# A change to a kernel

A Trainium2 kernel in raw Bass. Each change is traced through the code before it is run; then its result is given, and at the end why.

## The inputs

From the reference program:

~~~python
D_MODEL = 1024
BATCH = 1
SEQ = 256
DEPTH = 1
DEC_BATCH = 8
DEC_SEQ = 16
PAST_LEN = 128
CHUNK = 64
D_RNN = D_MODEL
N_LRU_BLOCKS = 16
LRU_BLOCK = D_RNN // N_LRU_BLOCKS
CONV_WIDTH = 4
LRU_C = 8.0
MLP_CHUNK = 128
N_MLP_GROUPS = 4
MLP_GROUP_DIM = D_MODEL // 8
D_MLP = N_MLP_GROUPS * MLP_GROUP_DIM
SPLITS = (D_RNN, 2 * D_RNN, 2 * D_RNN + D_MLP, 2 * D_RNN + 2 * D_MLP, 2 * D_RNN + 2 * D_MLP + D_MODEL)
N_IN = 2 * D_RNN + 2 * D_MLP + 2 * D_MODEL
N_EXPERTS = 32
TOP_K = 4
D_EXPERT = D_MODEL
SWIGLU_LIMIT = 7.0
SWIGLU_ALPHA = 1.702
MOE_BLOCK = 128
RMS_EPS = 1e-6
LN_EPS = 1e-5
kernel_name = "hawk_gmlp_moe_streaming_step"
_drawn_inputs = setup_inputs
def setup_inputs(seed: int = 0) -> dict:
    key = jax.random.key(seed)
    ks = iter(jax.random.split(key, 40))
    def nrm(shape, scale):
        return jax.random.normal(next(ks), shape, jnp.float32) * scale
    u_a = jax.random.uniform(next(ks), (DEPTH, D_RNN), jnp.float32, minval=0.9, maxval=0.999)
    return {
        "x_prompt": nrm((BATCH, SEQ, D_MODEL), 1.0),
        "x_sample": nrm((DEC_BATCH, DEC_SEQ, D_MODEL), 1.0),
        "state_conv": nrm((DEPTH, DEC_BATCH, CONV_WIDTH - 1, D_RNN), 1.0),
        "state_h": nrm((DEPTH, DEC_BATCH, D_RNN), 0.5),
        "norm1_g": 1.0 + nrm((DEPTH, D_MODEL), 0.02),
        "w_in": nrm((DEPTH, D_MODEL, N_IN), D_MODEL ** -0.5),
        "conv_w": nrm((DEPTH, CONV_WIDTH, D_RNN), CONV_WIDTH ** -0.5),
        "conv_b": nrm((DEPTH, D_RNN), 0.01),
        "w_rg": nrm((DEPTH, N_LRU_BLOCKS, LRU_BLOCK, LRU_BLOCK), LRU_BLOCK ** -0.5),
        "b_rg": nrm((DEPTH, D_RNN), 0.01),
        "w_ig": nrm((DEPTH, N_LRU_BLOCKS, LRU_BLOCK, LRU_BLOCK), LRU_BLOCK ** -0.5),
        "b_ig": nrm((DEPTH, D_RNN), 0.01),
        "lru_lambda": jnp.log(u_a) - jnp.log1p(-u_a),
        "ln_v_g": 1.0 + nrm((DEPTH, D_MLP), 0.02),
        "ln_v_b": nrm((DEPTH, D_MLP), 0.01),
        "w_s": nrm((DEPTH, N_MLP_GROUPS, MLP_CHUNK, MLP_CHUNK), MLP_CHUNK ** -0.5),
        "b_s": 1.0 + nrm((DEPTH, N_MLP_GROUPS, MLP_CHUNK), 0.1),
        "w_proj_a": nrm((DEPTH, D_RNN, D_MODEL), D_RNN ** -0.5),
        "w_proj_b": nrm((DEPTH, D_MLP, D_MODEL), D_MLP ** -0.5),
        "w_out": nrm((DEPTH, D_MODEL, D_MODEL), D_MODEL ** -0.5),
        "norm2_g": 1.0 + nrm((DEPTH, D_MODEL), 0.02),
        "w_router": nrm((DEPTH, D_MODEL, N_EXPERTS), D_MODEL ** -0.5),
        "b_router": nrm((DEPTH, N_EXPERTS), 0.01),
        "w_gate_up": nrm((DEPTH, N_EXPERTS, D_MODEL, 2 * D_EXPERT), D_MODEL ** -0.5),
        "b_gate_up": nrm((DEPTH, N_EXPERTS, 2 * D_EXPERT), 0.01),
        "w_down": nrm((DEPTH, N_EXPERTS, D_EXPERT, D_MODEL), D_EXPERT ** -0.5),
        "b_down": nrm((DEPTH, N_EXPERTS, D_MODEL), 0.01),
        "final_norm_g": 1.0 + nrm((D_MODEL,), 0.02),
    }
def setup_inputs(seed=0):
    import zlib
    import numpy as np
    out = dict(_drawn_inputs(seed))
    spreads = {}
    factors = {'b_rg': 23.801,
     'b_ig': 15.854,
     'ln_v_g': 2.831,
     'ln_v_b': 4.607,
     'b_gate_up': 8.0,
     'b_down': 8.0,
     'final_norm_g': 9.685}
    for name, (base, spread) in spreads.items():
        noise = np.random.default_rng([zlib.crc32(name.encode()), seed]).standard_normal(out[name].shape)
        drawn = base * np.exp(spread * noise) if base else spread * noise
        out[name] = __import__('jax').numpy.asarray(drawn.astype(out[name].dtype))
    for name, factor in factors.items():
        out[name] = (out[name] * factor).astype(out[name].dtype)
    return out
~~~

## The kernel

This version passes the check below. Parts that the changes do not touch are left out, as marked.

~~~python
from contextlib import ExitStack
import concourse.bass as bass
from concourse import mybir
ALU = mybir.AluOpType
ACT = mybir.ActivationFunctionType
F32 = mybir.dt.float32
F32R = mybir.dt.float32r
BF16 = mybir.dt.bfloat16
I32 = mybir.dt.int32
U32 = mybir.dt.uint32
AX_X = mybir.AxisListType.X
P = 128
D = 1024
CB = D // P
# ... lines 15 to 17 left out
TT = T // P
# ... lines 19 to 26 left out
RMS_EPS, LN_EPS = 1e-6, 1e-5
KB = 4
UC = 512
MIX_RING = 2
MIX_SPLIT = 3
SLOTS = 64
RING_AT = (65536, 73728, 81920, 90112, 155648, 163840, 49152, 57344, 0, 8192, 16384, 24576, 32768, 40960, 139264, 147456)
RINGS = len(RING_AT)
# ... lines 35 to 39 left out
WO_U = PA_U + 4
MIX_U = WO_U + 4
EXP_U = 12
WIDE_RANKS, SOLO_RANK, HALF_RANK = ((2, NE - 1), (3, NE - 2)), 4, NE - 3
PAIR_RANKS = [(r, r + 1) for r in range(5, HALF_RANK - 1, 2)]
PAIR, SOLO, HALF, WIDE = ((64, 0), (64, 1)), ((128, 0),), ((64, 0), (64, 0)), ((96, 0), (32, 1))
UNITS = ([((0, 1), PAIR)] + [(r, PAIR) for r in PAIR_RANKS[0:3]] + [(r, WIDE) for r in WIDE_RANKS] + [(r, PAIR) for r in PAIR_RANKS[3:5]]
         + [((SOLO_RANK,), SOLO)] + [(r, PAIR) for r in PAIR_RANKS[5:10]] + [((HALF_RANK,), HALF)] + [(r, PAIR) for r in PAIR_RANKS[10:12]])
NU = len(UNITS)
# ... lines 49 to 52 left out
LOADS = [EXP_U * sum(len(r) for r, _ in UNITS[:i_]) for i_ in range(NU + 1)]
# ... lines 54 to 57 left out
TABLE_ROWS = {1: (0, 5), 2: (10, 15), 3: (20,)}
LAST_ORDER = ((0, 0), (1, 0), (2, 0), (0, 1), (1, 1), (2, 1))
OVER_GROUP = 8
OVER_GROUPS = -(-(T * TOPK // (SLOTS + 1)) // OVER_GROUP)
OVER_N = OVER_GROUP * OVER_GROUPS + 1
COMBINE_BANKS = (4, 6, 4)
def landings(place):
    if place % 2 == 0:
        return place // RINGS + 1
    return sum(1 for f in FINE for q in range(PLACES[f], min(PLACES[f + 1], place + 1)) if q >= 0 and q % RINGS == place % RINGS)
def strips(shape):
    w = NE if shape is WIDE else SLOTS
    owner = [x for width, x in shape for _ in range(width // w)]
    return [(w * i, w, x) for i, x in enumerate(owner)]
# ... lines 72 to 82 left out
):
    base = (nc.sbuf_base + 31) // 32 * 32
    with ExitStack() as ctx:
        def at(name, offset, shape, dt=F32):
            return nc.alloc_sbuf_tensor_at(name, shape, dt, offset=base + offset)
        def sem(name):
            return ctx.enter_context(nc.semaphore(name))
        split = at("split", 0, [P, MIX_SPLIT, 2, KB, UC], F32R)
# ... lines 91 to 93 left out
        wexp = [w[:, 2 * D * i:2 * D * i + 2 * D] for w in wtwo for i in range(2)]
# ... lines 95 to 106 left out
        xt = at("xt", 102400, [P, CB, P])
# ... lines 108 to 115 left out
        act_t = at("act_t", 176128, [P, CB, P])
        gate_a = at("gate_a", 151552, [P, CB, T])
        xs = at("xs", 151552, [P, TT, D])
        scale = at("scale", 139264, [P, TT, P])
# ... lines 120 to 136 left out
        pick = at("pick", 186880, [P, TT, P])
# ... lines 138 to 149 left out
        fnb = at("fnb", 205824, [P, D])
        rows = at("rows", 209920, [ROWS, P])
        ident = at("ident", 210432, [P, P])
# ... lines 153 to 163 left out
        ones_b = at("ones_b", 101504, [P, P], BF16)
        onehot = at("onehot", 101760, [P, NE])
        zero_b = at("zero_b", 98944, [P, UC], BF16)
# ... lines 167 to 186 left out
        groups = at("groups", 189184, [1, OVER_GROUPS])
        group_n = at("group_n", 189216, [1, 1])
        over_v = at("over_v", 188416, [1, 3 * NE])
# ... lines 190 to 195 stand in the diff
        rt = small[:, 192:256]
        n2c = small[:, 256:264]
        n2p = small[:, 264:272]
        ps = ctx.enter_context(nc.psum_tensor("ps", [P, 8, 512], F32))
        x_loaded, rows_loaded = [sem(f"x_loaded{t}") for t in range(TT)], sem("rows_loaded")
        state_loaded, lruw_loaded, ws_loaded, ln_loaded = sem("state_loaded"), sem("lruw_loaded"), sem("ws_loaded"), sem("ln_loaded")
        late_loaded, y_loaded, bias_loaded = sem("late_loaded"), sem("y_loaded"), sem("bias_loaded")
# ... lines 203 to 209 stand in the diff
        zeroed = sem("zeroed")
        squared, rstd_in, rstd_out, scale_ready = sem("squared"), sem("rstd_in"), sem("rstd_out"), sem("scale_ready")
# ... lines 212 to 238 left out
        gathered, xt_ready, tg_ready, pick_tg_ready, out_ready, combined, y_added, gcol_ready = (
            sem("gathered"), sem("xt_ready"), sem("tg_ready"), sem("pick_tg_ready"), sem("out_ready"), sem("combined"),
            sem("y_added"), sem("gcol_ready"))
        wexp_used, gu_mm, clipped, up_clipped, silu_done, act_ready, act_turned, act_t_high, act_t_low = (
# ... lines 243 to 249 stand in the diff
        sq3, r3_in, r3_out, out_final, stored = (
            sem("sq3"), sem("r3_in"), sem("r3_out"), [sem(f"out_final{t}") for t in range(TT)], sem("stored"))
        def halves(w):
# ... lines 253 to 271 left out
        def exp_two(e, m):
            if m < CB // 2:
                return wgu_two[bass.ds(e, 1), m].rearrange("o p n -> (o p) n")
            return wdn_two[bass.ds(e, 1), m - CB // 2].rearrange("o p n -> (o p) n")
# ... lines 276 to 283 left out
        def _(sp):
# ... lines 285 to 339 left out
            def load_pass(unit, later, ids, ring, last=False):
                for n in range(0, EXP_U * len(ids), 2):
                    m, x, slot = n // 2 // len(ids), n // 2 % len(ids), (unit + n) % RINGS
                    sp.wait_ge(wexp_used, later + (unit + n - ring(n) + 2))
                    if last and m == CB // 2 - 1:
                        sp.dma_start(wexp[slot][:], exp_two(ids[x], m)[:, 0:2 * D]).then_inc(exp_landed[slot], 16)
                        if x == len(ids) - 1:
                            for z in range(len(ids)):
                                sp.dma_start(wexp[slot + 1 - 2 * (x - z)][:], exp_two(ids[z], m)[:, 2 * D:4 * D]).then_inc(last_gate_up, 16)
                        continue
                    if last and m == EXP_U // 2 - 1:
                        sp.dma_start(wexp[slot][:], exp_two(ids[x], m)[:, 0:2 * D]).then_inc(exp_landed[slot], 16)
                        continue
                    sp.dma_start(wtwo[slot // 2][:], exp_two(ids[x], m)).then_inc(exp_landed[slot], 16)
# ... lines 354 to 367 left out
            for it in range(OVER_AT + 1, LAST):
                if it in FINE:
                    load_fine(LOADS[it], PLACES[it], later, ranked(it))
                else:
# ... lines 372 to 381 stand in the diff
            for c in range(2):
                sp.wait_ge(out_final[2], c + 1)
                sp.dma_start(y_sample.rearrange("b s d -> (b s) d")[:, UC * c:UC * c + UC], y[:, 2, UC * c:UC * c + UC]).then_inc(stored, 16)
            sp.wait_ge(stored, 9 * 16)
        @block.gpsimd
        def _(pool):
            step = [0]
            def link(ins):
                step[0] += 1
                ins.then_inc(pool_step, 1)
                pool.wait_ge(pool_step, step[0])
            link(pool.memset(ident[:], 0.0))
            pool.affine_select(out=ident[:], in_=ident[:], compare_op=ALU.not_equal, fill=1.0, base=0,
                               pattern=[[-1, P]], channel_multiplier=1).then_inc(const_ready, 1)
            pool.memset(lruw[:], 0.0).then_inc(zeroed, 1)
            pool.memset(ws_raw[:, 1], 0.0).then_inc(zeroed, 1)
            pool.memset(xpad[:, :, 0:CW - 1], 0.0).then_inc(const_ready, 1)
# ... lines 399 to 449 left out
            def picks(it, shape):
                pool.wait_ge(column_ready, it)
                pool.sem_inc(column_seen, 1)
                for t in range(TT):
                    s0 = 0
# ... lines 455 to 477 left out
            def prepare(it, unit):
                ranks, shape = UNITS[unit]
                ids = [pool.value_load(order_i[0:1, r:r + 1], min_val=0, max_val=NE - 1) for r in ranks]
# ... lines 481 to 507 left out
        def _(act):
# ... lines 509 to 589 left out
            def square(k, t):
# ... lines 591 to 594 left out
                act.activation(squares[:, UC * (n % 2):UC * (n % 2) + UC], y[:, t, UC * k:UC * k + UC], ACT.Square,
                               accum_out=rt[:, 48 + n:49 + n]).then_inc(sq2, 1)
            def evacuate_turned(k, t):
                act.wait_ge(y_turned, TT * k + t + 1)
                act.activation(yt[:, 4 * k:4 * k + 4, t * P:(t + 1) * P],
                               ps[:, 4 + t, :].rearrange("p (c t) -> p c t", t=P), ACT.Copy).then_inc(yt_ready, 1)
            def normalise(t):
                act.activation(xn2[:, t, :], y[:, t, :], ACT.Copy, scale=rt[:, 8 + t:9 + t]).then_inc(xn2_ready, 1)
# ... lines 603 to 608 left out
            square(1, 1)
            act.wait_ge(r2_in, 1)
            act.activation(rt[:, 8:10], rt[:, 4:6], ACT.Sqrt).then_inc(r2_out, 1)
            evacuate_turned(1, 1)
            act.wait_ge(quarters_mm, 1)
            act.activation(logits_q[:], ps[:, 3, 0:T], ACT.Copy).then_inc(quarters_ready, 1)
            act.wait_ge(unit_used, MIX_U)
            act.wait_ge(r2_out, 1)
            normalise(0)
            square(1, 2)
            normalise(1)
            act.wait_ge(r2_in, 2)
            act.activation(rt[:, 10:11], rt[:, 6:7], ACT.Sqrt).then_inc(r2_out, 1)
            act.wait_ge(r2_out, 2)
            normalise(2)
            act.preload_act_table(ACT.Exp)
            act.wait_ge(top_ready, TT)
# ... lines 626 to 628 left out
            def evacuate_tokens(it, halves_, gain):
                for k in halves_:
                    act.wait_ge(gathered, it * 2 + (k + 1))
                    for c in range(4):
# ... lines 633 to 648 stand in the diff
                    for c in range(2):
                        act.wait_ge(last_mm, c + 1)
                        act.activation(out_h[:, UC * c:UC * c + UC], ps[:, 6 + c, :], ACT.Copy, scale=gate_now[:, 0:1]).then_inc(last_high, 1)
                    return
                act.wait_ge(wexp_used, used + EXP_U * loads)
                act.activation(out_h[:], ps[:, 6:8, :].rearrange("p a b -> p (a b)"), ACT.Copy, scale=gate_now[:, 0:1]).then_inc(out_high, 1)
            act.wait_ge(stored, 5 * 16)
            act.wait_ge(n2p_loaded, 16)
            act.wait_ge(gathered, 2)
# ... lines 658 to 674 left out
            for i, (t, c) in enumerate(LAST_ORDER):
# ... lines 676 to 678 left out
                if n >= 2:
                    act.wait_ge(sq3, n - 1)
                act.activation(squares3[:, n % 2], ps[:, 2 * t + c, :], ACT.Square,
                               accum_out=rt[:, 32 + TT * c + t:33 + TT * c + t]).then_inc(sq3, 1)
# ... lines 683 to 688 stand in the diff
            def link(ins):
                step[0] += 1
                ins.then_inc(dve_step, 1)
                dve.wait_ge(dve_step, step[0])
            def low(n):
                dve.wait_ge(high_done, n + 1)
                dve.tensor_tensor(split_l[:, n % MIX_SPLIT], raw[:, n % MIX_RING],
                                  split_h[:, n % MIX_SPLIT].bitcast(F32), ALU.subtract).then_inc(low_done, 1)
            def token_scale(t):
                dve.wait_ge(rstd_out, t + 1)
                dve.tensor_scalar(scale[:, t, :], ident[:], st8[:, 8 + t:9 + t], None, ALU.mult).then_inc(scale_ready, 1)
            dve.wait_ge(const_ready, 1)
            for t in range(TT):
# ... lines 702 to 705 left out
                if t == 1:
                    dve.wait_ge(rows_turned, 1)
                    link(dve.tensor_copy(cols[:], ps[:, 7, T:T + N2_R]))
                    dve.tensor_copy(n2c, ps[:, 7, T + N2_R:T + ROWS]).then_inc(rows_copied, 1)
            def low_part(j):
                dve.wait_ge(high_done, 1)
                dve.tensor_tensor(split_l[:, 0, j], raw[:, 0, j], split_h[:, 0, j].bitcast(F32),
                                  ALU.subtract).then_inc(low_first if j < KB - 1 else low_done, 1)
# ... lines 714 to 742 left out
            def lru(hf):
                cs = slice(4 * hf, 4 * hf + 4)
# ... lines 745 to 764 left out
            def lru_split(hf):
                cs = slice(4 * hf, 4 * hf + 4)
# ... lines 767 to 863 left out
            def add_mix(k, t):
                wait_part(dve, wo_mm, TT, k, t, WO_U + 2 * k + 1)
                dve.tensor_tensor(y[:, t, UC * k:UC * k + UC], y[:, t, UC * k:UC * k + UC], ps[:, 4 * (1 - k) + t, :],
                                  ALU.add).then_inc(y_ready, 1)
            def mean_square(ts, squared_parts, done):
# ... lines 869 to 872 left out
                dve.reciprocal(rt[:, 4 + n:4 + m], rt[:, 4 + n:4 + m]).then_inc(r2_in, 1)
            def top_four(t):
                dve.wait_ge(r2_out, 1 if t < 2 else 2)
                dve.wait_ge(logits_mm, t + 1)
                link(dve.scalar_tensor_tensor(out=lg[:, t], in0=ps[:, LOGIT_BANKS[t], 0:NE], scalar=rt[:, 8 + t:9 + t], in1=brb[:],
                                              op0=ALU.mult, op1=ALU.add))
                link(dve.max(mx[:, t, :], lg[:, t, :]))
                link(dve.memset(mx[:, t, TOPK:8], 3.0e38))
                link(dve.match_replace(lgr[:, t], mx[:, t, :], lg[:, t], -3.0e38))
                dve.tensor_tensor(mask[:, t], lg[:, t], lgr[:, t], ALU.not_equal).then_inc(mask_ready, 1)
                dve.tensor_scalar(rt[:, 16 + t:17 + t], mx[:, t, 0:1], -1.0, None, ALU.mult).then_inc(top_ready, 1)
# ... lines 884 to 891 left out
            dve.tensor_tensor(wr[:], wr[:], n2c.unsqueeze(2).broadcast_to([P, CB, NE]), ALU.mult).then_inc(wr_ready, 1)
            dve.wait_ge(late_loaded, 4 * 16)
            link(dve.tensor_copy(bdn_hl[:], bdn[:]))
            link(dve.tensor_tensor(bdn_hl[NE:2 * NE, :], bdn[NE:2 * NE, :], bdn_hl[NE:2 * NE, :].bitcast(F32), ALU.subtract))
            add_mix(1, 0)
            add_mix(1, 1)
            mean_square(slice(0, 2), TT + 2, 1)
            top_four(0)
            top_four(1)
            add_mix(1, 2)
            def positions(t):
                dve.wait_ge(pos_mm, t + 1)
                dve.wait_ge(mask_ready, t + 1)
                link(dve.scalar_tensor_tensor(out=pos_q[:, t], in0=mask[:, t], scalar=FAR, in1=ps[:, POS_BANKS[t], P:P + NE],
                                              op0=ALU.mult, op1=ALU.add))
                return dve.tensor_tensor(pick[:, t].rearrange("p (x s) -> p x s", x=2), iota_p[:, 0:SLOTS].unsqueeze(1).broadcast_to([P, 2, SLOTS]),
                                         pos_q[:, t, 0:2].unsqueeze(2).broadcast_to([P, 2, SLOTS]), ALU.is_equal)
            dve.wait_ge(const_ready, 6)
            positions(0).then_inc(pick_early, 1)
            positions(1).then_inc(pick_early, 1)
            for half in range(2):
                dve.wait_ge(y_turned, 2 * TT)
                dve.tensor_copy(yt[:, 4 + 2 * half:6 + 2 * half, 2 * P:3 * P],
                                ps[:, 6, 256 * half:256 * half + 256].rearrange("p (c t) -> p c t", t=P)).then_inc(yt_ready, 1)
            mean_square(slice(2, 3), 2 * TT, 2)
            top_four(2)
            positions(2).then_inc(pick_ready, 1)
            dve.wait_ge(stored, 5 * 16)
            dve.wait_ge(gathered, 1)
            for c in range(4):
                i_ = dve.tensor_scalar(xt[:, c, :], ps[:, 2, c * P:(c + 1) * P], n2c[:, c:c + 1], None, ALU.mult)
            i_.then_inc(xt_first, 1)
            dve.wait_ge(pos_mm, TT + 1)
            dve.tensor_copy(cnt[:], ps[:, COUNT_BANK, P:P + NE])
            dve.wait_ge(top_exp, 1)
            link(dve.tensor_tensor(ex[:], ex[:], mask[:], ALU.mult))
            link(dve.tensor_reduce(rt[:, 20:20 + TT], ex[:], AX_X, ALU.add))
            link(dve.reciprocal(rt[:, 24:24 + TT], rt[:, 20:20 + TT]))
            link(dve.tensor_tensor(gat[:], ex[:], rt[:, 24:24 + TT].unsqueeze(2).broadcast_to([P, TT, NE]), ALU.mult))
            dve.tensor_scalar(gtab[:, :, :, 0], gat[:], 1.0 / ALPHA, None, ALU.mult).then_inc(gtab_ready, 1)
            dve.tensor_copy(gat3[:], gat[:].unsqueeze(2).broadcast_to([P, TT, 3, NE])).then_inc(gat3_ready, 1)
            def token_gates(it, split, first=False):
# ... lines 934 to 940 left out
                dve.tensor_copy(tg[split:P, 0:1], ps[split:P, b, 2:3]).then_inc(tg_ready, 1)
# ... lines 942 to 946 left out
            dve.tensor_tensor(gat_t[2 * NE:3 * NE, :], ps[2 * NE:3 * NE, 6, 0:T], gat_t[2 * NE:3 * NE, :].bitcast(F32),
                              ALU.subtract).then_inc(gat_ready, 1)
# ... lines 949 to 996 left out
            def add_to_tokens(it, t):
                dve.wait_ge(combined, it * TT + (t + 1))
                b = COMBINE_BANKS[t]
                dve.tensor_tensor(y[:, t, :], y[:, t, :], ps[:, b:b + 2, :].rearrange("p a b -> p (a b)"), ALU.add).then_inc(y_added, 1)
# ... lines 1001 to 1006 stand in the diff
                for j in range(1 if half else 2):
                    if j == 0 and not half:
# ... lines 1009 to 1012 left out
                    dve.tensor_scalar(u1[:, j], ps[:, 2 + j, :], LIMIT, -LIMIT, ALU.min, ALU.max).then_inc(up_clipped, n)
                    dve.wait_ge(up_clipped, it * 2 + (j + 1))
                    dve.wait_ge(silu_done, it * 2 + (j + 1))
                    dve.scalar_tensor_tensor(out=u1[:, j], in0=u1[:, j], scalar=1.0, in1=g1[:, j],
                                             op0=ALU.add, op1=ALU.mult).then_inc(act_ready, n)
                dve.wait_ge(act_turned, it * 2 + 2)
                if half:
                    dve.nop().then_inc(act_t_low, 1)
                else:
                    dve.tensor_copy(act_t[:, 4:8, :].rearrange("p c s -> p (c s)"), ps[:, 1, :]).then_inc(act_t_low, 1)
# ... lines 1023 to 1025 left out
                if not split:
                    dve.wait_ge(gate_ready, it + 1)
                    for c in range(2):
                        dve.wait_ge(last_high, c + 1)
                        dve.scalar_tensor_tensor(out=out_l[:, UC * c:UC * c + UC], in0=ps[:, 6 + c, :], scalar=gate_now[:, 0:1],
                                                 in1=out_h[:, UC * c:UC * c + UC].bitcast(F32), op0=ALU.mult, op1=ALU.subtract).then_inc(last_low, 1)
# ... lines 1032 to 1035 left out
                dve.scalar_tensor_tensor(out=out_l[:], in0=ps[:, 6:8, :].rearrange("p a b -> p (a b)"), scalar=gate_now[:, 0:1],
                                         in1=out_h[:].bitcast(F32), op0=ALU.mult, op1=ALU.subtract).then_inc(out_ready, 1)
# ... lines 1038 to 1042 left out
            with dve.Fori(0, OVER_GROUPS) as a:
                with dve.If(a < groups_on):
                    for b in range(OVER_GROUP):
                        experts_pass(a * OVER_GROUP + (OVER_AT + b), a * (OVER_GROUP * EXP_U) + (LOADS[OVER_AT] + b * EXP_U), 1, split_of(OVER_AT))
                dve.nop()
            for it in range(OVER_AT, NU):
# ... lines 1049 to 1072 stand in the diff
        @block.tensor
        def _(pe):
            def three(out, a_h, a_l, b_h, b_l, start, stop):
# ... lines 1076 to 1078 left out
            pe.wait_ge(const_ready, 1)
# ... lines 1080 to 1087 left out
            pe.transpose(ps[:, 7, T:T + ROWS], rows[:], ident[0:ROWS, 0:ROWS]).then_inc(rows_turned, 1)
# ... lines 1089 to 1166 left out
            pe.wait_ge(const_ready, 4)
# ... lines 1168 to 1188 left out
            def mix_tokens(k, h, t, js=range(KB)):
                n = WO_U + 2 * k + h
                pe.wait_ge(low_done, n + 1)
                pe.wait_ge(mrg_ready, 4 * (h + 1))
                for j in js:
                    ts_ = slice(t * P, (t + 1) * P)
                    i_ = three(ps[:, 4 * (1 - k) + t, :], mrg_h[:, KB * h + j, ts_], mrg_l[:, KB * h + j, ts_],
                               split_h[:, n % MIX_SPLIT, j, :], split_l[:, n % MIX_SPLIT, j, :],
                               h == 0 and j == 0, h == 1 and j == KB - 1)
                if js[-1] == KB - 1:
                    if t == TT - 1:
                        i_.then_inc(unit_used, 1)
                    elif h:
                        i_.then_inc(wo_mm, 1)
            def turn_tokens(k, t):
# ... lines 1204 to 1230 left out
            mix_tokens(1, 1, 1)
            turn_tokens(1, 0)
            mix_tokens(1, 0, 2, range(0, 2))
            turn_tokens(1, 1)
            mix_tokens(1, 0, 2, range(2, 4))
            pe.wait_ge(yt_ready, TT + 2)
            router_strips(1, 2).then_inc(quarters_mm, 1)
            mix_tokens(1, 1, 2, range(0, 2))
            pe.wait_ge(quarters_ready, 1)
            pe.wait_ge(const_ready, 5)
            for t in range(TT):
                i_ = pe.matmul(ps[:, LOGIT_BANKS[t], 0:NE], logits_q[:, t * P:(t + 1) * P], onehot[:], start=True, stop=t < 2)
                if t < 2:
                    i_.then_inc(logits_mm, 1)
            mix_tokens(1, 1, 2, range(2, 4))
            def count_before(s_):
                pe.wait_ge(mask_ready, s_ + 1)
                for t in range(s_, TT):
                    i_ = pe.matmul(ps[:, POS_BANKS[t], P:P + NE], tri[:] if s_ == t else ones_b[:], mask[:, s_, :], start=s_ == 0, stop=s_ == t)
                    if t == s_:
                        i_.then_inc(pos_mm, 1)
            def first_tokens(t, cs):
                pe.wait_ge(xn2_ready, t + 1)
                if t < 2:
                    pe.wait_ge(pick_early, t + 1)
                else:
                    pe.wait_ge(pick_ready, 1)
                for c in cs:
                    i_ = pe.matmul(ps[:, 2 + c // 4, c % 4 * P:(c % 4 + 1) * P], xn2[:, t, c * P:(c + 1) * P], pick[:, t],
                                   start=False, stop=t == TT - 1 and c % 4 == 3)
                    if t == TT - 1 and c % 4 == 3:
                        i_.then_inc(gathered, 1)
            count_before(0)
            count_before(1)
            turn_tokens(1, 2)
            pe.wait_ge(const_ready, 6)
            for b in (2, 3):
                pe.matmul(ps[:, b, :], ones_b[:], zero_b[:], start=True, stop=False)
            first_tokens(0, range(0, 3))
            for c in range(4):
                if c % 2 == 0:
                    pe.wait_ge(yt_ready, TT + 3 + c // 2)
                i_ = pe.matmul(ps[:, LOGIT_BANKS[2], 0:NE], yt[:, 4 + c, 2 * P:3 * P], wr[:, 4 + c, :], start=False, stop=c == 3)
            i_.then_inc(logits_mm, 1)
            first_tokens(0, range(3, 8))
            first_tokens(1, range(0, 1))
            count_before(2)
            first_tokens(1, range(1, 8))
            first_tokens(2, range(0, 8))
            for t in range(TT):
                i_ = pe.matmul(ps[:, COUNT_BANK, P:P + NE], ones_b[:], mask[:, t, :], start=t == 0, stop=t == TT - 1)
            i_.then_inc(pos_mm, 1)
            def gather(it, fine):
                pe.wait_ge(pick_ready, it + 1)
                for c in range(CB):
                    for t in range(TT):
                        if fine:
                            rows_ = xn2[:, t, c * P:(c + 1) * P]
# ... lines 1289 to 1291 left out
                    if c % 4 == 3:
                        i_.then_inc(gathered, 1)
# ... lines 1294 to 1309 left out
            def add_up(it, first, tiles):
                if first:
                    pe.wait_ge(gat_ready, 1)
                else:
                    pe.wait_ge(out_ready, it)
                    pe.wait_ge(pick_tg_ready, it)
                    pe.wait_ge(y_added, it * TT)
                for t in tiles:
                    if t == 2:
                        pe.wait_ge(y_added, it * TT + 1)
# ... lines 1320 to 1323 left out
            def turn(it, j, fine, n=1):
                pe.wait_ge(act_ready, it * 2 + (j + 1))
                for c in range(4):
                    if fine:
                        rows_ = u1[:, j, 2 * P * (c // 2):2 * P * (c // 2 + 1)].rearrange("p (q k) -> p k q", k=2)[:, c % 2, :]
                    else:
                        rows_ = u1[:, j].rearrange("p (q k) -> p k q", k=4)[:, c, :]
# ... lines 1331 to 1337 stand in the diff
                def landed(k):
                    for x in range(experts):
                        slot, count = place(k, x) % RINGS, 16 * landings(place(k, x))
                        pe.wait_ge(exp_landed[slot], later * 16 + count if later is not None and slot in OVER_SLOTS else count)
                half = shape is HALF
                if first:
                    pe.wait_ge(xt_first, 1)
# ... lines 1345 to 1358 stand in the diff
                            at_ = UC * (b + n) if half else UC * b
                            i_ = pe.matmul(ps[s0:s0 + w, b, :], xt[:, k, s0:s0 + w],
                                           wexp[place(k, x) % RINGS][:, at_:at_ + UC], start=k == 0, stop=k == CB - 1)
                            if k == CB - 1 and b == 2 and (n == 0 if half else n == len(strips(shape)) - 1):
# ... lines 1363 to 1369 stand in the diff
                        for b in (0, 2) if half else range(4):
                            if half:
                                pe.matmul(ps[:, b, :], sel[:], bias_hl[:, UC * b:UC * b + UC], start=False, stop=False)
                                i_ = pe.matmul(ps[:, b, :], sel_up[:], bias_hl[:, UC * b + UC:UC * b + 2 * UC], start=False, stop=False)
# ... lines 1374 to 1382 left out
                    if k == 1:
                        add_up(it, first, (0, 1))
                    if k == 3:
                        add_up(it, first, (2,))
# ... lines 1387 to 1430 stand in the diff
                    elif m % 2 == 1 and not last:
                        i_.then_inc(wexp_used, 2 * experts)
            for it in range(OVER_AT):
                experts_pass(it, LOADS[it], None, len(UNITS[it][0]), UNITS[it][1], it == 0, False, it in FINE, it + 1 in FINE)
# ... lines 1435 to 1445 left out
            pe.wait_ge(y_added, done * TT)
            for t, c in LAST_ORDER:
# ... lines 1448 to 1450 left out
                pe.matmul(o, pick_tg[:, t * P:(t + 1) * P], out_l[:, UC * c:UC * c + UC], start=False, stop=True).then_inc(last_combined, 1)
# ... lines 1452 to 1467 left out
    for i, (shape, dtype) in enumerate(_OUTS):
# ... lines 1469 to 1473 left out
~~~

## The check

Each version is built for the chip and then run in the instruction-level simulator with its race detector on. The run must end, and the outputs must be finite and agree with the reference within bounds. A version can fail by a data race, a semaphore race, a deadlock, NaN or inf, wrong values, a read of memory that it has not written, or a refusal by the build. The simulator fills memory that was never written with NaN and refuses most reads of bytes that still belong to an earlier tile.

## Change 1, to the kernel above

~~~diff
--- before.py
+++ after.py
@@ -190,6 +190,9 @@
         xn2 = at("xn2", 126976, [P, TT, D])
         squares = at("squares", 201728, [P, D])
         squares3 = at("squares3", 126976, [P, 2, UC])
+        y_h = at("y_h", 126976, [P, TT, D], F32R)
+        y_l = at("y_l", 189440, [P, TT, D], F32R)
+        ident_r = at("ident_r", 210432, [P, P], F32R)
         lam8 = small[:, 128:152]
         bn = small[:, 152:170].rearrange("p (t k) -> p t k", k=6)
         bnm = small[:, 170:176].rearrange("p (t k) -> p t k", k=2)
@@ -203,7 +206,7 @@
         fnb_loaded, n2p_loaded = sem("fnb_loaded"), sem("n2p_loaded")
         mix_landed = [sem(f"mix_landed{i}") for i in range(MIX_RING)]
         exp_landed = [sem(f"exp_landed{i}") for i in range(RINGS)]
-        last_landed = [[sem(f"last_landed{k}{x}") for x in range(2)] for k in range(2)]
+        last_landed = [[sem(f"last_landed{c}{x}") for x in range(2)] for c in range(2)]
         last_gate_up = sem("last_gate_up")
         high_done, low_done, unit_used = sem("high_done"), sem("low_done"), sem("unit_used")
         const_ready, pool_step, dve_step = sem("const_ready"), sem("pool_step"), sem("dve_step")
@@ -243,7 +246,7 @@
             sem("wexp_used"), sem("gu_mm"), sem("clipped"), sem("up_clipped"), sem("silu_done"), sem("act_ready"),
             sem("act_turned"), sem("act_t_high"), sem("act_t_low"))
         out_high, gate_ready = sem("out_high"), sem("gate_ready")
-        r3_mean = sem("r3_mean")
+        y_split, gained = sem("y_split"), sem("gained")
         pick_early, xt_first, gates_first = sem("pick_early"), sem("xt_first"), sem("gates_first")
         last_mm, last_high, last_low, last_combined = (
             sem("last_mm"), sem("last_high"), sem("last_low"), sem("last_combined"))
@@ -372,10 +375,10 @@
                     load_pass(LOADS[it], later, ranked(it), lambda n: RINGS)
             ids = ranked(LAST)
             load_pass(LOADS[LAST], later, ids, lambda n: RINGS, True)
-            for k in range(2):
+            for c in range(2):
                 for x in range(len(ids)):
-                    sp.dma_start(wexp[(LOADS[NU] - 2 * len(ids) + 2 * x + 1) % RINGS][:, D * k:D * k + D],
-                                 exp_two(ids[x], EXP_U // 2 - 1)[:, D * (2 + k):D * (3 + k)]).then_inc(last_landed[k][x], 16)
+                    sp.dma_start(wexp[(LOADS[NU] - 2 * len(ids) + 2 * x + 1) % RINGS].rearrange("p (k n) -> p k n", n=D)[:, :, UC * c:UC * c + UC],
+                                 exp_two(ids[x], EXP_U // 2 - 1).rearrange("p (k n) -> p k n", n=D)[:, 2:4, UC * c:UC * c + UC]).then_inc(last_landed[c][x], 16)
             for t in range(2):
                 sp.wait_ge(out_final[t], 1)
                 sp.dma_start(y_prompt[:, t * P:(t + 1) * P, :].rearrange("o p d -> (o p) d"), y[:, t, :]).then_inc(stored, 16)
@@ -633,16 +636,22 @@
                         i_ = act.activation(xt[:, 4 * k + c, :], ps[:, 4 + k, c * P:(c + 1) * P], ACT.Copy, scale=gain[:, 4 * k + c:4 * k + c + 1])
                     i_.then_inc(xt_ready, 1)
             def experts_pass(it, used, loads, last, half=False, gain=n2p):
-                for j in range(1 if half else 2):
+                def activate(j):
                     act.wait_ge(clipped, it * 2 + (j + 1))
                     act.activation(g1[:, j], g1[:, j], ACT.Silu, scale=ALPHA).then_inc(silu_done, 2 if half else 1)
+                def keep_turned():
+                    act.wait_ge(act_turned, it * 2 + 1)
+                    act.activation(act_t[:, 0:4, :].rearrange("p c s -> p (c s)"), ps[:, 0, :], ACT.Copy).then_inc(act_t_high, 1)
+                activate(0)
                 if last:
+                    keep_turned()
+                    activate(1)
                     act.preload_act_table(ACT.Sqrt)
                 else:
+                    if not half:
+                        activate(1)
                     evacuate_tokens(it + 1, (0,), gain)
-                act.wait_ge(act_turned, it * 2 + 1)
-                act.activation(act_t[:, 0:4, :].rearrange("p c s -> p (c s)"), ps[:, 0, :], ACT.Copy).then_inc(act_t_high, 1)
-                if not last:
+                    keep_turned()
                     evacuate_tokens(it + 1, (1,), gain)
                 act.wait_ge(gate_ready, it + 1)
                 if last:
@@ -683,6 +692,9 @@
                 n += 1
             act.wait_ge(r3_in, 1)
             act.activation(rt[:, 40:40 + TT], rt[:, 44:44 + TT], ACT.Sqrt).then_inc(r3_out, 1)
+            act.wait_ge(gained, 2)
+            act.wait_ge(r3_out, 1)
+            act.activation(y[:, 0, :], y[:, 0, :], ACT.Copy, scale=rt[:, 40:41]).then_inc(out_final[0], 1)
         @block.vector
         def _(dve):
             step = [0]
@@ -1001,6 +1013,10 @@
             def experts_pass(it, used, loads, split, table_rows=(), half=False):
                 for t in range(TT):
                     add_to_tokens(it, t)
+                    if not split:
+                        dve.wait_ge(y_added, it * TT + (t + 1))
+                        link(dve.tensor_copy(y_h[:, t], y[:, t]))
+                        dve.tensor_tensor(y_l[:, t], y[:, t], y_h[:, t].bitcast(F32), ALU.subtract).then_inc(y_split, 1)
                 for row in table_rows:
                     over_tables(row)
                 n = 2 if half else 1
@@ -1049,24 +1065,28 @@
                 experts_pass(groups_on * OVER_GROUP + it, groups_on * (OVER_GROUP * EXP_U) + LOADS[it], len(UNITS[it][0]),
                              split_of(it + 1) if it < LAST else None, half=UNITS[it][1] is HALF)
             dve.wait_ge(y_added, (groups_on * OVER_GROUP + LAST) * TT + TT)
+            def summed(t):
+                return ps[:, 2 * t:2 * t + 2, :].rearrange("p a b -> p (a b)")
             def gain(t, cs):
-                dve.scalar_tensor_tensor(out=y[:, t, cs], in0=ps[:, 2 * t:2 * t + 2, :].rearrange("p a b -> p (a b)")[:, cs],
-                                         scalar=rt[:, 40 + t:41 + t], in1=fnb[:, cs], op0=ALU.mult, op1=ALU.mult).then_inc(out_final[t], 1)
+                dve.scalar_tensor_tensor(out=y[:, t, cs], in0=summed(t)[:, cs], scalar=rt[:, 40 + t:41 + t], in1=fnb[:, cs],
+                                         op0=ALU.mult, op1=ALU.mult).then_inc(out_final[t], 1)
+            def gain_early(c):
+                dve.wait_ge(sq3, 1 + 2 * c)
+                dve.tensor_tensor(y[:, 0, UC * c:UC * c + UC], ps[:, c, :], fnb[:, UC * c:UC * c + UC], ALU.mult).then_inc(gained, 1)
+            dve.wait_ge(fnb_loaded, 16)
             for c in range(2):
                 dve.wait_ge(last_combined, TT * c + TT)
                 i_ = dve.bn_stats(bn[:, c, :], ps[:, 4 + c, :])
-            link(i_)
+                gain_early(c)
+            dve.wait_ge(sq3, 4)
+            dve.tensor_tensor(rt[:, 44:46], rt[:, 32:34], rt[:, 32 + TT:34 + TT], ALU.add)
             link(dve.bn_aggr(bnm[:, 0, :], bn[:, 0:2, :].rearrange("p t k -> p (t k)")))
-            link(dve.scalar_tensor_tensor(out=rt[:, 46:47], in0=bnm[:, 0, 0:1], scalar=bnm[:, 0, 0:1], in1=bnm[:, 0, 1:2],
-                                          op0=ALU.mult, op1=ALU.add))
-            dve.tensor_scalar(rt[:, 46:47], rt[:, 46:47], RMS_EPS, None, ALU.add)
-            dve.wait_ge(sq3, 4)
-            link(dve.tensor_tensor(rt[:, 44:46], rt[:, 32:34], rt[:, 32 + TT:34 + TT], ALU.add))
+            dve.scalar_tensor_tensor(out=rt[:, 46:47], in0=bnm[:, 0, 0:1], scalar=bnm[:, 0, 0:1], in1=bnm[:, 0, 1:2],
+                                     op0=ALU.mult, op1=ALU.add)
             link(dve.tensor_scalar(rt[:, 44:46], rt[:, 44:46], 1.0 / D, RMS_EPS, ALU.mult, ALU.add))
+            link(dve.tensor_scalar(rt[:, 46:47], rt[:, 46:47], RMS_EPS, None, ALU.add))
             dve.reciprocal(rt[:, 44:44 + TT], rt[:, 44:44 + TT]).then_inc(r3_in, 1)
-            dve.wait_ge(fnb_loaded, 16)
             dve.wait_ge(r3_out, 1)
-            gain(0, slice(0, D))
             gain(1, slice(0, D))
             for c in range(2):
                 gain(2, slice(UC * c, UC * c + UC))
@@ -1331,7 +1351,9 @@
                     i_ = pe.transpose(ps[:, j, c * P:(c + 1) * P], rows_, ident[:])
                 i_.then_inc(act_turned, n)
             def keep_tokens(t, c):
-                pe.matmul(ps[:, 2 * t + c, :], ident[:], y[:, t, UC * c:UC * c + UC], start=True, stop=False)
+                pe.wait_ge(y_split, t + 1)
+                for part in (y_h, y_l):
+                    pe.matmul(ps[:, 2 * t + c, :], ident_r[:], part[:, t, UC * c:UC * c + UC], start=part is y_h, stop=False)
             def experts_pass(it, unit, later, experts, shape, first, last, fine=False, fine_next=False):
                 def place(k, x):
                     return unit + experts * k + x if fine else unit + 2 * (experts * (k // 2) + x) + k % 2
@@ -1345,14 +1367,17 @@
                 else:
                     pe.wait_ge(tg_ready, it + 1)
                     pe.wait_ge(xt_ready, it * 2 + 2)
-                for k in range(CB):
+                steps = [(k, (0, 2) if half else (0, 2, 1, 3)) for k in range(CB)]
+                if last:
+                    steps[CB - 2:] = [(k, bs) for bs in ((0, 2), (1, 3)) for k in (CB - 2, CB - 1)]
+                for k, bs in steps:
                     if fine or k % 2 == 0:
                         landed(k)
                     if last and k == CB - 1:
                         pe.wait_ge(last_gate_up, 16 * experts)
                     if first and k == 4:
                         pe.wait_ge(xt_ready, 2)
-                    for b in (0, 2) if half else (0, 2, 1, 3):
+                    for b in bs:
                         if first and k == 0 and b == 3:
                             pe.wait_ge(xt_ready, 2)
                         for n, (s0, w, x) in enumerate(strips(shape)):
@@ -1363,7 +1388,7 @@
                                 i_.then_inc(gu_mm, 1)
                     if fine:
                         i_.then_inc(wexp_used, experts)
-                    elif k % 2 == 1:
+                    elif k % 2 == 1 and bs[-1] in (2 * half, 3):
                         i_.then_inc(wexp_used, 2 * experts)
                     if k == 0:
                         pe.wait_ge(sel_ready, it + 1)
@@ -1387,44 +1412,47 @@
                 if not last:
                     pe.wait_ge(y_added, it * TT + TT)
                     gather(it + 1, fine_next)
+                turn(it, 0, fine, 2 if half else 1)
                 if last:
-                    pe.wait_ge(y_added, it * TT + TT)
                     keep_tokens(2, 0)
                     keep_tokens(2, 1)
-                turn(it, 0, fine, 2 if half else 1)
-                if last:
-                    pe.wait_ge(up_clipped, it * 2 + 2)
-                    keep_tokens(1, 0)
-                if not half:
-                    turn(it, 1, fine)
-                if last:
-                    keep_tokens(1, 1)
                 if not last:
+                    if not half:
+                        turn(it, 1, fine)
                     token_gates(it + 1)
+                    pe.wait_ge(act_t_low, it + 1)
                 pe.wait_ge(act_t_high, it + 1)
-                pe.wait_ge(act_t_low, it + 1)
                 if half:
                     pe.matmul(ps[SLOTS:P, 6, :], ones_b[:, 0:SLOTS], zero_b[:], start=True, stop=True)
                     pe.matmul(ps[0:SLOTS, 7, :], ones_b[:, 0:SLOTS], zero_b[:], start=True, stop=True)
                 for m in range(CB // 2):
                     if fine or m % 2 == 0:
                         landed(CB + m)
-                    for kk in range(2):
+                    if last and m == CB // 2 // 2:
+                        pe.wait_ge(act_t_low, it + 1)
+                    last_one = last and m == CB // 2 - 1
+                    for kk, c in [(kk, c) for c in range(2) for kk in range(2)] if last_one else [(kk, c) for kk in range(2) for c in range(2)]:
                         k = 2 * m + kk
-                        if last and m == CB // 2 - 1:
+                        if last_one:
                             for x in range(experts):
-                                pe.wait_ge(last_landed[kk][x], 16)
-                        for c in range(2):
-                            for n, (s0, w, x) in enumerate(strips(shape)):
-                                if half and n != c:
-                                    continue
-                                act_ = act_t[:, k % 4, SLOTS * (k // 4):SLOTS * (k // 4) + SLOTS] if half else act_t[:, k, s0:s0 + w]
-                                i_ = pe.matmul(ps[s0:s0 + w, 6 + c, :], act_, wexp[place(CB + m, x) % RINGS][:, D * kk + UC * c:D * kk + UC * c + UC],
-                                               start=k == 0, stop=k == CB - 1)
-                            if last and k == CB - 1:
-                                i_.then_inc(last_mm, 1)
+                                pe.wait_ge(last_landed[c][x], 16)
+                        for n, (s0, w, x) in enumerate(strips(shape)):
+                            if half and n != c:
+                                continue
+                            act_ = act_t[:, k % 4, SLOTS * (k // 4):SLOTS * (k // 4) + SLOTS] if half else act_t[:, k, s0:s0 + w]
+                            i_ = pe.matmul(ps[s0:s0 + w, 6 + c, :], act_, wexp[place(CB + m, x) % RINGS][:, D * kk + UC * c:D * kk + UC * c + UC],
+                                           start=k == 0, stop=k == CB - 1)
+                        if last_one and kk == 1:
+                            i_.then_inc(last_mm, 1)
+                        if last and m == 0 and kk == 0 and c == 1:
+                            turn(it, 1, fine)
                     if last and m == 0:
+                        pe.wait_ge(up_clipped, it * 2 + 2)
+                        keep_tokens(1, 0)
+                        keep_tokens(1, 1)
+                    if last and m == 1:
                         keep_tokens(0, 0)
+                        pe.wait_ge(act_t_low, it + 1)
                         keep_tokens(0, 1)
                     if fine:
                         i_.then_inc(wexp_used, experts)
~~~

### Trace

1. Hunks in order.
 - `y_h` (126976, F32R, 12288 B, over `xn2` and `squares3`), `y_l` (189440, 12288 B) and `ident_r` (over `ident`) are added.
 - `last_landed` is re-indexed by column half c. `r3_mean` goes; `y_split` and `gained` come.
 - SP: the last down weights arrive in column halves, k = 2..3 together.
 - ACT `experts_pass`: `activate`/`keep_turned` are reordered. The ACT tail gains a scaling of `y[:, 0]`.
 - DVE: `y_h`/`y_l` are made in the last pass. The tail gains `gain_early` and loses `link(i_)` after `bn_stats`.
 - PE: `keep_tokens` takes two F32R parts. The last gate/up steps are regrouped, turn 1 moves into the down loop, and the down loop runs c-major for the last m.

2. Does `y_h` overwrite `xn2` that is still being read? The gather for the last pass is issued by PE in the pass before. The last pass's `add_to_tokens` waits `combined`, which comes from later PE matmuls, and matmuls complete in program order. The bytes are 126976 + 12288 = 139264, where `scale` and a ring slot begin. `squares3` shares the first 4096 B, but the ACT squares follow `last_combined`, after PE has consumed `y_h`. Closed.

3. `y_l` covers 189440..201728, ending where `squares` begins. `groups` (12 B) and `group_n` lie below 189440. Other tenants of that range are in left-out lines, so nothing is concluded.

4. `ident_r` is written as `ident` by the Pool memset and select, and `const_ready` was waited on by PE long before. Values 0 and 1 survive F32R. Both matmul operands are F32R and the output is fp32 in one bank. The Trainium skill does not say whether the builder asks for an F32R producer under that name.

5. DVE last pass, t = 0: `add_to_tokens`, then `dve.wait_ge(y_added, it * TT + (t + 1))`, then the linked copy to `y_h`, then `y_l` with `y_split`. Each read has its own wait. `y_split` reaches 1, 2, 3, and `keep_tokens(t, c)` waits t + 1. The removed PE wait for `y_added` at it*TT+TT is implied by `y_split >= 3` in `keep_tokens(2, 0)`, ahead of any write to banks 4 to 7.

6. Gate/up regrouping in the last pass (PAIR, not half): the tail steps are (6,(0,2)), (7,(0,2)), (6,(1,3)), (7,(1,3)). `gu_mm` fires once, at k=7, b=2, when banks 0 and 2 are complete. `bs[-1] in (2 * half, 3)` is false at (7,(0,2)), as 2 is not in (0,3), and true at (7,(1,3)), so `wexp_used` gains its 4 once. For a HALF unit bs[-1] = 2 matches 2*1. Earlier k end in 3. The k==0, 1 and 3 blocks run once. Counts hold.

7. Can ACT and PE block each other? ACT runs `activate(0)`, `keep_turned` (needs turn 0), `activate(1)`. PE runs turn 0 (needs `act_ready` 1, hence silu 0), then `keep_tokens(2, *)`, waits `act_t_high`, issues m=0, kk=0, c=0 and c=1, then turn 1, which needs `act_ready` 2 and hence `activate(1)`. `activate(1)` follows `keep_turned`, already satisfiable. No cycle.

8. Banks: turn 1 writes bank 1 after DVE's clip of the gate, implied by `act_ready`. `keep_tokens(1, *)` writes banks 2 and 3 after `up_clipped` it*2+2. `keep_tokens(0, 0)` writes bank 0 after `act_t_high`; bank 1 waits `act_t_low`. m = 2 (k = 4, 5) also waits `act_t_low`, while m = 0, 1 need only `act_t[:, 0:4]`. For m = 3 the order is (k=6,c=0), (7,0), (6,1), (7,1), so `last_mm` fires with bank 6 complete, then bank 7. All fit.

9. SP: c=0 brings columns 0..511 of both k = 6 and k = 7 into `last_landed[0][x]`. PE waits `last_landed[c][x]` for 16, one DMA per semaphore. The slot is the one used before, behind the same `load_pass` wait.

10. Tail, PSUM: `gain_early(0)` reads bank 0 after sq3 1, and `gain_early(1)` bank 1 after sq3 3. Taking t = 2 as skipped by the left-out lines (n wraps to four squares, as `wait_ge(sq3, 4)` implies), sq3 counts (0,0), (1,0), (0,1), (1,1). ACT is therefore past each bank when DVE reads it. ACT's in-place scale waits `gained` 2 and its own `r3_out`.

11. Tail, `bn`: is `bn_stats` complete before `bn_aggr` reads it? For c=1 the DVE stream is `bn_stats(bn[:, 1, :])`, wait sq3 3, `tensor_tensor` to `y` with `gained`, wait sq3 4, `tensor_tensor` to `rt[:, 44:46]`, then `link(dve.bn_aggr(... bn[:, 0:2, :] ...))`. The removed `link(i_)` was the only wait on `bn_stats`. The `link` around `bn_aggr` waits after issuing it, so it cannot cover its input.

12. Could another wait cover it? sq3 comes from ACT squares gated by PE's `last_combined`; none depends on a DVE instruction after `bn_stats(1)`. `gained` is waited on by ACT only, and ACT reaches that wait after all the squares. So no semaphore path runs from either `bn_stats` to `bn_aggr`.

13. Do the two intervening operations suffice? The Trainium skill says the drain does not make a same-engine read-after-write safe. It also reports that, in measurement, one intervening Vector operation removed the staleness, so silicon values could be right. Yet that is timing, not an ordering edge. The kernel waits in like places: ACT's `wait_ge(sq3, n - 1)` guards a `squares3` write two instructions back, and its `wait_ge(r2_out, 1)` guards `rt` across other activations. A detector that works from semaphores finds the write and read of `bn` unordered.

14. The rest of the tail: `rt[:, 44:46]` is covered by the link on `bn_aggr`. `bnm` is covered by the same link. `rt[:, 46:47]` is covered by the next link, and the reciprocal by the last one. Only `bn` lacks an edge.

15. Weighing: banks, counts and waits elsewhere close. The unordered pair on `bn` exists on every schedule and would be met in the tail as a race report. The doubt is whether the detector accepts two intervening operations on one engine; unseen tenants of `y_l` are a smaller doubt. The forecast is a data race on `bn`.

Verdict before the run: it fails with a data race (chance of passing: 33 in 100).

### Result

The version read memory that it had not written, or went out of bounds.

~~~text
RuntimeError: Attempt to read data for sbuf tensor ident_r_157 (id: 114) accessed memory that's potentially conflicting with
  - ident_116 (line 87, 
~~~

## Trying a fix

The message, cut after "line 87,", says a read through ident_r_157 met bytes belonging to ident_116. The change allocates `ident_r` at 210432, `ident`'s offset and size, and writes nothing under that name: Pool's memset and select write `ident`, and `keep_tokens` reads `ident_r`. Step 4 counted that as written. `y_h` and `y_l` are each written under their own names first. The repair needs one owner for the bytes and an F32R write: `ident_r` owns them, `ident` becomes its F32 view, and Pool copies the finished identity in place into F32R before `const_ready`. A second allocation would rest on unseen tenants. The unordered `bn` pair of step 11, which this stop may hide, gets its wait back too.

~~~diff
--- before.py
+++ after.py
@@ -150,5 +150,6 @@
         fnb = at("fnb", 205824, [P, D])
         rows = at("rows", 209920, [ROWS, P])
-        ident = at("ident", 210432, [P, P])
+        ident_r = at("ident_r", 210432, [P, P], F32R)
+        ident = ident_r[:].bitcast(F32)
         iota_s = at("iota_s", 209920, [P, P])
         cols = at("cols", 210944, [P, N2_R])
@@ -193,5 +194,4 @@
         y_h = at("y_h", 126976, [P, TT, D], F32R)
         y_l = at("y_l", 189440, [P, TT, D], F32R)
-        ident_r = at("ident_r", 210432, [P, P], F32R)
         lam8 = small[:, 128:152]
         bn = small[:, 152:170].rearrange("p (t k) -> p t k", k=6)
@@ -395,6 +395,7 @@
                 pool.wait_ge(pool_step, step[0])
             link(pool.memset(ident[:], 0.0))
-            pool.affine_select(out=ident[:], in_=ident[:], compare_op=ALU.not_equal, fill=1.0, base=0,
-                               pattern=[[-1, P]], channel_multiplier=1).then_inc(const_ready, 1)
+            link(pool.affine_select(out=ident[:], in_=ident[:], compare_op=ALU.not_equal, fill=1.0, base=0,
+                                    pattern=[[-1, P]], channel_multiplier=1))
+            pool.tensor_copy(ident_r[:], ident[:]).then_inc(const_ready, 1)
             pool.memset(lruw[:], 0.0).then_inc(zeroed, 1)
             pool.memset(ws_raw[:, 1], 0.0).then_inc(zeroed, 1)
@@ -1080,5 +1081,5 @@
                 gain_early(c)
             dve.wait_ge(sq3, 4)
-            dve.tensor_tensor(rt[:, 44:46], rt[:, 32:34], rt[:, 32 + TT:34 + TT], ALU.add)
+            link(dve.tensor_tensor(rt[:, 44:46], rt[:, 32:34], rt[:, 32 + TT:34 + TT], ALU.add))
             link(dve.bn_aggr(bnm[:, 0, :], bn[:, 0:2, :].rearrange("p t k -> p (t k)")))
             dve.scalar_tensor_tensor(out=rt[:, 46:47], in0=bnm[:, 0, 0:1], scalar=bnm[:, 0, 0:1], in1=bnm[:, 0, 1:2],
~~~

Writer and readers now share one allocation, so the refused read should go. `const_ready` still rises once for the identity, no space is added, and `link` keeps its own counts. The wait behind the `rt` sum also orders both `bn_stats` writes before `bn_aggr`. Risks are Pool's F32R copy, a build rule about F32R operands, left-out uses of `ident` that need a tensor rather than a view, and unseen tenants of `y_l`. A pass is somewhat likelier than not. Chance of passing: 66 in 100.

The patched version was refused by the build.

~~~text
DOES NOT COMPILE: [INTERNAL_ERROR] [NCC_INLA001] Unhandled exception with message: === BIR verification failed ===
Reason: Instruction output is consumed by FP32r matmult I-13288 but is not rounded to FP32r
Instruction: I-2636
Opcode: TensorScalarAffineSelect
Instruction Source: (TensorScalarAffineSelect: I-2636)Source Kernel "kernel:"File "kernel.py",line 397
Output index: 0
Argument AP:
Access Pattern: [[128,128],[1,128]]
Offset: 0
Memory Location: {ident_r_116}@SB<0,226944>(128x512)#Internal DebugInfo: <ident_r_116||[128, 128]>
[cut]
~~~

### A second try, on top of the first

The first fault's remedy fell short: the build now refuses the version before the simulator runs, so neither the read nor `bn` was tried again. I-2636 is Pool's TensorScalarAffineSelect at line 397, which writes the F32 view of memory location ident_r_116, and FP32r matmult I-13288 consumes that location. The later Pool copy covers every byte, yet the verifier still rejects this earlier writer. The repair must leave the F32R copy as the only Pool writer of `ident_r`. The memset and select therefore build the identity in a separate F32 tensor at 40960, the start of `split_l`'s third slot: `split` starts at 0, each slot takes 16384 B, and its low half lies 8192 B in. DVE writes `split_l` only after `const_ready`.

~~~diff
--- before.py
+++ after.py
@@ -152,4 +152,5 @@
         ident_r = at("ident_r", 210432, [P, P], F32R)
         ident = ident_r[:].bitcast(F32)
+        ident_raw = at("ident_raw", 40960, [P, P])
         iota_s = at("iota_s", 209920, [P, P])
         cols = at("cols", 210944, [P, N2_R])
@@ -394,8 +395,8 @@
                 ins.then_inc(pool_step, 1)
                 pool.wait_ge(pool_step, step[0])
-            link(pool.memset(ident[:], 0.0))
-            link(pool.affine_select(out=ident[:], in_=ident[:], compare_op=ALU.not_equal, fill=1.0, base=0,
+            link(pool.memset(ident_raw[:], 0.0))
+            link(pool.affine_select(out=ident_raw[:], in_=ident_raw[:], compare_op=ALU.not_equal, fill=1.0, base=0,
                                     pattern=[[-1, P]], channel_multiplier=1))
-            pool.tensor_copy(ident_r[:], ident[:]).then_inc(const_ready, 1)
+            pool.tensor_copy(ident_r[:], ident_raw[:]).then_inc(const_ready, 1)
             pool.memset(lruw[:], 0.0).then_inc(zeroed, 1)
             pool.memset(ws_raw[:, 1], 0.0).then_inc(zeroed, 1)
~~~

The only printed writer of `ident_r` now has an F32R output, and all readers keep that one allocation. Pool's wait after the select orders the copy, and `const_ready` orders the copy before DVE's first `split_l` write. No new space is claimed beyond 512 B that the mix fills later. Remaining risks are an unseen early tenant at 40960, the verifier's view of a Pool copy, tenants of `y_l`, and a hidden race in the tail. These leave a pass likelier than not. Chance of passing: 69 in 100.

The patched version passed the check.

The run confirms that `ident_r` with one F32R copy as its only printed writer satisfies build and simulator; the patched version was not run on a chip. The build's message asks only that the writers round to FP32r, so a sole writer is one way to meet it, not a must. For the refused read the patch only quiets the check: the matmuls still read the same zeros and ones, now under one owner. The F32R `keep_tokens` stays. It gives up 512 B at 40960 until the mix; that those bytes are free so early rests on left-out lines, as does the layout of `split_l`. The `bn` wait is not proven necessary; `link(i_)` after the loop should also serve (not run).

## Why change 1 failed

The check refuses most reads of bytes that still belong to another tile, and ownership goes by allocation, not by address. Before the change `keep_tokens` multiplied by `ident[:]`, the name that Pool wrote.

The first try met a second rule, from the build's message: an `affine_select` output that an FP32r matmul consumes must be rounded to FP32r, and a later rounding copy does not excuse the earlier select.

In the failing version a chip would likely read the same zeros and ones, so only the checker objects here (not run on a chip).

The trace in hindsight. Step 4 went wrong. It closes on value and ordering, assuming that a write through one allocation counts for another at the same offset. Searching the printed code for a writer of `ident_r` finds none. Step 4's remaining doubt concerned the builder, not ownership; the first try shows that the builder does ask for rounded F32R writers once the tensor has writers.

Step 15 therefore ranked wrongly: the `ident_r` read comes in the last pass's `keep_tokens(2, 0)`, before the tail that holds `bn`, and on every schedule.

The `bn` finding of steps 11 to 14 is not tested by these runs. The patched version does not have that gap: its `link` around the `rt[:, 44:46]` sum waits for an instruction behind both `bn_stats` on the strictly in-order Vector queue. Whether the gap alone would have been reported is not run.

To carry over. When a change allocates a new tensor over live bytes, find a write through that allocation, or through a view of it, before its first read; equal bytes and correct ordering do not satisfy a check that tracks which tensor owns them. Where an F32R matmul reads the tensor, see also that writers such as an `affine_select` round to F32R.
